# Transformer block with gated delta heads, stick-breaking heads and modulated FFN

A Trainium2 kernel in Tile, and a series of changes to it. Each change is traced through the code, then its result is given.

The kernel runs one transformer block on [128, 16, 256] data: modulated norms, a projection in four K groups, four pairs of gated delta-rule heads, eight stick-breaking heads, an output projection and a convolutional feed-forward in three groups. Most weights stream through two `raw` buffers, are split into F32R high and low parts, and are multiplied by `mm3` into PSUM tiles of tag `m`; the other PSUM tiles have tags `g` and `s`. `Plan` records every instruction with its operand boxes, and `schedule` places the ops greedily by `prio` under data preds and tag slots. `pin` then turns each engine's order, and the order of slot claims across engines, into NoSync edges. Semaphores, the order of accesses within a PSUM bank and the slots themselves come from Tile, so the pinned order has to be one that Tile can follow.

## The inputs

The reference program's inputs, by name, type and shape:

~~~text
x: float32 [1, 256, 2048]
c: float32 [1, 2048]
w_ada: float32 [1, 2048, 12288]
b_ada: float32 [1, 12288]
norm1: float32 [1, 2048]
w_in: float32 [1, 2048, 7184]
conv_qkv: float32 [1, 4, 3072]
a_log: float32 [1, 8]
dt_bias: float32 [1, 8]
gdn_norm: float32 [1, 128]
sb_q_norm: float32 [1, 128]
sb_k_norm: float32 [1, 128]
w_out: float32 [1, 2048, 2048]
norm2: float32 [1, 2048]
w_up: float32 [1, 2048, 11264]
conv_ffn: float32 [1, 3, 5632]
w_down: float32 [1, 5632, 2048]
~~~

## The kernel

This version passes the check below.

~~~python
import math
from contextlib import contextmanager
import concourse.bass as bass
import concourse.tile as tile
from concourse import mybir
F32 = mybir.dt.float32
F32R = mybir.dt.float32r
I32 = mybir.dt.int32
U8 = mybir.dt.uint8
AF = mybir.ActivationFunctionType
ALU = mybir.AluOpType
P = 128
T = 256
D = 2048
KT = D // P
HD = 128
NH = 8
NPR = NH // 2
CH = 64
DFF = 5632
FT = DFF // P
EPS = 1e-6
KGROUPS = [4, 4, 4, 4]
NATIVE = [(4, 20), (4, 20), (4, 20), ()]
FGROUPS = [16, 16, 12]
SPW = 1024
BIAS = {}
TABLES = {"silu": "silu_and_others", "el": "natural_log_exp_and_others"}
SHIFT1, SCALE1, GATE1, SHIFT2, SCALE2, GATE2 = (16 * i for i in range(6))
C_ID, C_ONE, C_TRI, C_NEG, C_ADD, C_CHM, C_I16 = 0, 128, 256, 384, 512, 640, 896
C_W = 1152
V_BADA, V_N1, V_N2, V_CQ, V_GN, V_SQ, V_SK, V_CF, V_AL, V_DT = (
    0, 96, 112, 128, 224, 225, 226, 227, 359, 360)
V_W = 361
class Op:
    def __init__(self, i, eng, bias):
        self.i, self.eng, self.bias = i, eng, bias
        self.ins, self.dur, self.preds, self.succs, self.uses = [], 0.0, set(), [], set()
        self.prio = self.ready = self.start = self.end = 0.0
class Plan:
    LAT = 0.2
    def __init__(self, tc):
        self.tc, self.ops, self.hist, self.tiles = tc, [], {}, {}
        self.open, self.grouped, self.label = None, False, ""
    @staticmethod
    def region(ap):
        t = ap.tensor
        if not hasattr(t, "tag_meta"):
            return t.name, None, (0, 1, 0, 1)
        dims = [(int(s), int(c)) for s, c in ap.ap]
        row = math.prod(int(s) for s in list(t.shape)[1:])
        if getattr(t, "name", "").startswith("scr"):
            return t.name, t, (0, 1, 0, 1)
        p0, lo = divmod(int(ap.offset), row)
        hi = lo + sum((c - 1) * abs(s) for s, c in dims[1:]) + 1
        return t.name, t, (p0, p0 + dims[0][1], lo, hi)
    def add(self, eng, ins, dur, reads, writes, after=()):
        op = self.open
        if op is None:
            op = Op(len(self.ops), eng, BIAS.get(self.label, 0.0))
            self.ops.append(op)
            if self.grouped:
                self.open = op
        assert op.eng == eng
        op.ins.append(ins)
        op.dur += dur
        op.preds.update(a.i for a in after)
        for write, aps in ((False, reads), (True, writes)):
            for ap in aps:
                name, t, box = self.region(ap)
                if t is not None and "_ps_" in t.tag and eng != "PE":
                    write, box = True, (0, P, 0, 512)
                if t is not None:
                    if name not in self.tiles:
                        self.tiles[name] = (t.tag, int(t.tag_meta.bufs))
                    op.uses.add(name)
                elif not name.startswith("scr"):
                    continue
                keep = []
                for j, w, b in self.hist.get(name, ()):
                    if b[0] < box[1] and box[0] < b[1] and b[2] < box[3] and box[2] < b[3] and (w or write):
                        op.preds.add(j)
                        if write and b[0] >= box[0] and b[1] <= box[1] and b[2] >= box[2] and b[3] <= box[3]:
                            continue
                    keep.append((j, w, b))
                keep.append((op.i, write, box))
                self.hist[name] = keep
        op.preds.discard(op.i)
        return op
    @contextmanager
    def group(self):
        outer, self.grouped = self.grouped, True
        yield
        if not outer:
            self.grouped, self.open = False, None
    @contextmanager
    def named(self, label):
        old, self.label = self.label, label
        yield
        self.label = old
    def schedule(self):
        ops = self.ops
        for o in ops:
            for j in o.preds:
                ops[j].succs.append(o.i)
        for o in reversed(ops):
            o.prio = o.dur + self.LAT + max((ops[s].prio for s in o.succs), default=0.0)
            if o.eng == "SP":
                o.prio += 2.0
        queue, slots, left, freed, taken, granted_at = {}, {}, {}, {}, {}, {}
        for name, (tag, bufs) in self.tiles.items():
            queue.setdefault(tag, []).append(name)
            slots.setdefault(tag, [None] * bufs)
            left[name], freed[name] = 0, 0.0
        for o in ops:
            for name in o.uses:
                left[name] += 1
        granted = {tag: [] for tag in queue}
        engines = ("PE", "DVE", "ACT", "POOL", "SP")
        clock, issue, dma = dict.fromkeys(engines, 0.0), {e: [] for e in engines}, 0.0
        need = [len(o.preds) for o in ops]
        cand = {e: {o.i for o in ops if o.eng == e and not need[o.i]} for e in engines}
        def free(tag):
            best = None
            for k, name in enumerate(slots[tag]):
                if name is None or not left[name]:
                    t = 0.0 if name is None else freed[name]
                    if best is None or t < best[0]:
                        best = (t, k)
            return best
        def earliest(o):
            t = max(clock[o.eng], o.ready)
            for name in o.uses:
                if name in taken:
                    t = max(t, granted_at[name])
                    continue
                tag = self.tiles[name][0]
                if queue[tag][len(granted[tag])] != name:
                    return None
                f = free(tag)
                if f is None:
                    return None
                t = max(t, f[0])
            return t
        for _ in range(len(ops)):
            pick = None
            for e in engines:
                can = [(t, i) for i in cand[e] if (t := earliest(ops[i])) is not None]
                if not can:
                    continue
                limit = min(can)[0] + 0.05
                t, i = max((x for x in can if x[0] <= limit), key=lambda x: ops[x[1]].prio + ops[x[1]].bias)
                if pick is None or t < pick[0]:
                    pick = (t, i)
            if pick is None:
                raise RuntimeError("no instruction can be placed: " + str([(e, len(c)) for e, c in cand.items()]))
            t, i = pick
            o = ops[i]
            e = o.eng
            cand[e].discard(i)
            for name in o.uses:
                if name in taken:
                    continue
                tag = self.tiles[name][0]
                granted_at[name], k = free(tag)
                slots[tag][k] = name
                granted[tag].append(name)
                taken[name] = o
            o.start = t
            if e == "SP":
                dma = max(t + 1.3, dma) + o.dur
                o.end, clock[e] = dma + 0.6, t + 0.45
            else:
                clock[e] = t + o.dur
                o.end = clock[e] + self.LAT
            for name in o.uses:
                left[name] -= 1
                freed[name] = max(freed[name], o.end)
            for k in o.succs:
                need[k] -= 1
                ops[k].ready = max(ops[k].ready, o.end if ops[k].eng != e or e == "SP" else clock[e] + 0.03)
                if not need[k]:
                    cand[ops[k].eng].add(k)
            issue[e].append(o)
        return issue, [[taken[name] for name in v] for v in granted.values()]
    def pin(self):
        issue, granted = self.schedule()
        print("plan", max(o.end for o in self.ops), {e: round(sum(o.dur for o in v), 1) for e, v in issue.items()})
        info = mybir.DependencyInfo(mybir.DependencyClass.NoSync, mybir.DependencyReason.DATA)
        def edge(a, b):
            self.tc.add_manual_dep(a, b.name, info, reason="issue order")
        for line in issue.values():
            line = [ins for o in line for ins in o.ins]
            for a, b in zip(line, line[1:]):
                edge(b, a)
        for line in granted:
            for a, b in zip(line, line[1:]):
                if a is not b and a.eng != b.eng:
                    edge(b.ins[0], a.ins[0])
class Engine:
    def __init__(self, plan, eng, name):
        self.plan, self.eng, self.name = plan, eng, name
    def __getattr__(self, method):
        fn = getattr(self.eng, method)
        def call(*a, after=(), **k):
            r = fn(*a, **k)
            named = [k[x] for x in ("bias", "scale") if hasattr(k.get(x), "tensor")]
            aps = [x for x in a if hasattr(x, "tensor")]
            writes, reads = aps[:1], aps[1:] + named
            if "accum_out" in k:
                writes.append(k["accum_out"])
            if method == "copy_predicated":
                reads.append(aps[0])
            return self.plan.add(self.name, r.ins, self.cost(method, aps, named), reads, writes, after)
        return call
    def cost(self, method, aps, named):
        if not aps:
            return 1.28
        n = math.prod(int(c) for _, c in list(aps[0].ap)[1:])
        if self.name == "PE":
            if method == "transpose":
                return 0.11
            m = math.prod(int(c) for _, c in list(aps[2].ap)[1:])
            return m / 2400 + 0.0025 if aps[1].dtype == F32R else max(0.215, m / 600 + 0.01)
        if self.name == "SP":
            big = max(math.prod(int(c) for _, c in x.ap) for x in aps)
            return max(0.06, big * 4 / 360e3)
        if self.name == "ACT":
            return 0.833e-3 * n + 0.094 + 0.093 * len(named)
        if self.name == "DVE":
            fast = method in ("tensor_copy", "memset", "tensor_scalar")
            return (0.55e-3 if fast else 1.0417e-3) * n + 0.068 + 0.06 * any(x.shape[-1] == 1 for x in aps[1:])
        return 1.0e-3 * n + 0.1
def trunk(tc, xT, cvec, wada, wg, wba, wsb, wout, wup, wdown, cst, msk, vecs, out):
    nc = tc.nc
    plan = Plan(tc)
    act, dve, pe, pool, sp = (Engine(plan, e, n) for e, n in (
        (nc.scalar, "ACT"), (nc.vector, "DVE"), (nc.tensor, "PE"), (nc.gpsimd, "POOL"), (nc.sync, "SP")))
    sb_cm = tc.tile_pool(name="sb", bufs=1)
    ps_cm = tc.tile_pool(name="ps", bufs=1, space=bass.MemoryType.PSUM)
    dr_cm = tc.tile_pool(name="dr", bufs=1, space=bass.MemoryType.DRAM)
    with sb_cm as sb, ps_cm as ps_, dr_cm as dr:
        body(tc, plan, act, dve, pe, pool, sp, sb, ps_, dr,
             xT, cvec, wada, wg, wba, wsb, wout, wup, wdown, cst, msk, vecs, out)
        plan.pin()
def body(tc, plan, act, dve, pe, pool, sp, sb, ps_, dr,
         xT, cvec, wada, wg, wba, wsb, wout, wup, wdown, cst, msk, vecs, out):
    def keep(name, shape, dt=F32):
        return sb.tile(shape, dt, name=name)
    BUFS = {"raw": 2, "ada": 2, "whi": 3, "wlo": 3, "kq": 4, "v": 4, "z": 4, "rr": 1, "tall": 1, "big": 1,
            "u": 1, "dec": 1, "kbg": 1, "kdec": 2, "vb": 1, "R": 2, "wT": 1, "Pt": 2, "vn": 2, "S": 2,
            "ob": 8, "xq": 2, "xv": 1, "vt": 2, "r": 1, "L": 1, "s": 1, "a": 1}
    def tmp(name, tag, shape, dt=F32):
        return sb.tile(shape, dt, name=name, tag=tag, bufs=BUFS[tag])
    def gps(name):
        return ps_.tile([P, 512], F32, name=name, tag="g", bufs=3)
    def sps(name):
        return ps_.tile([P, 512], F32, name=name, tag="s", bufs=2)
    def mps():
        return ps_.tile([P, T], F32, name="mps", tag="m", bufs=3)
    tabs = {"silu": [], "el": []}
    def use_tables(kind):
        other = "silu" if kind == "el" else "el"
        tabs["load"] = act.preload_act_table_set(TABLES[kind], after=tabs[other])
        tabs[other], tabs[kind] = [], []
    def expln(*a, **k):
        tabs["el"].append(act.activation(*a, after=[tabs["load"]], **k))
    def silu(y, x):
        tabs["silu"].append(act.activation(y, x, AF.Silu, after=[tabs["load"]]))
    c_sb = keep("c_sb", [P, C_W])
    m_sb = keep("m_sb", [P, 2, CH], U8)
    v_sb = keep("v_sb", [P, V_W])
    sc_b = keep("sc_b", [P, D])
    sp.dma_start(sc_b, cvec.partition_broadcast(P))
    sp.dma_start(v_sb, vecs)
    sp.dma_start(c_sb, cst)
    use_tables("silu")
    silu(sc_b, sc_b)
    use_tables("el")
    ident = c_sb[:, C_ID:C_ID + P]
    ones = c_sb[:, C_ONE:C_ONE + P]
    tri = c_sb[:, C_TRI:C_TRI + P]
    negones = c_sb[:, C_NEG:C_NEG + P]
    addm = c_sb[:, C_ADD:C_ADD + P]
    chm = c_sb[:, C_CHM:C_CHM + T]
    kc = keep("kc", [P, 4])
    for i, v in enumerate((EPS, 1.0, -0.5 * math.log(HD), 0.0)):
        dve.memset(kc[:, i:i + 1], v)
    eps_c, one_c, lsc_c, zero_c = (kc[:, i:i + 1] for i in range(4))
    def rsqrt(dst, src, mean):
        expln(dst, src, AF.Ln, bias=eps_c, scale=mean)
        expln(dst, dst, AF.Exp, bias=zero_c, scale=-0.5)
    mod = keep("mod", [P, 96])
    parts = keep("parts", [P, 96, 2])
    count = {"ada": 0, "split": 0}
    def ada(f0, n, tags=("ada",)):
        with plan.named("ada"):
            for f in range(f0, f0 + n):
                for j in range(2):
                    s = slice(j * 1024, (j + 1) * 1024)
                    raw = tmp("rawa", tags[count["ada"] % len(tags)], [P, 1024])
                    count["ada"] += 1
                    sp.dma_start(raw, wada[f, :, s])
                    dve.scalar_tensor_tensor(raw, raw, 1.0, sc_b[:, s], ALU.mult, ALU.mult,
                                             accum_out=parts[:, f, j:j + 1])
            m = mod[:, f0:f0 + n]
            dve.tensor_tensor(m, parts[:, f0:f0 + n, 0], parts[:, f0:f0 + n, 1], ALU.add)
            dve.tensor_tensor(m, m, v_sb[:, V_BADA + f0:V_BADA + f0 + n], ALU.add)
    def load(src, n, native=False, tags=(("whi", "wlo"),)):
        with plan.named("w"):
            raw = tmp("raw", "raw", [P, D])
            dst = raw[:, :n]
            sp.dma_start(dst if len(src.shape) == 2 else dst.rearrange("p (a b) -> p a b", a=src.shape[1]), src)
            if native:
                return raw
            wt = []
            for c in range(0, n, SPW):
                e = min(n, c + SPW)
                ht, lt = tags[count["split"] % len(tags)]
                count["split"] += 1
                hi, lo = tmp("whi", ht, [P, SPW], F32R), tmp("wlo", lt, [P, SPW], F32R)
                act.copy(hi[:, :e - c], raw[:, c:e])
                dve.tensor_tensor(lo[:, :e - c], raw[:, c:e], hi[:, :e - c].bitcast(F32), ALU.subtract)
                wt.append((hi, lo))
            return wt
    def mm3(ps, wt, c0, xh, xl, first, last, w=P):
        hi, lo = wt[c0 // SPW]
        c0 = c0 % SPW
        a, b = hi[:, c0:c0 + w], lo[:, c0:c0 + w]
        with plan.group():
            pe.matmul(ps, a, xh, start=first, stop=False)
            pe.matmul(ps, a, xl, start=False, stop=False)
            pe.matmul(ps, b, xh, start=False, stop=last)
    hh = [keep(f"hh{k}", [P, T], F32R) for k in range(KT)]
    hl = [keep(f"hl{k}", [P, T], F32R) for k in range(KT)]
    xs = tmp("xs", "big", [P, KT, T])
    for k4 in range(4):
        sp.dma_start(xs[:, 4 * k4:4 * k4 + 4], xT[:, 4 * k4:4 * k4 + 4])
    ssq = gps("ssq")
    r1 = tmp("r1", "Pt", [P, T])
    for k4 in range(4):
        sq = tmp("sq", "kq", [P, 4, T])
        act.activation(sq, xs[:, 4 * k4:4 * k4 + 4], AF.Square)
        with plan.group():
            for k in range(4):
                pe.matmul(ssq[:, :T], ones, sq[:, k], start=(k4 == 0 and k == 0), stop=(k4 == 3 and k == 3))
    rsqrt(r1, ssq[:, :T], 1.0 / D)
    for k4 in range(4):
        dve.tensor_tensor(xs[:, 4 * k4:4 * k4 + 4], xs[:, 4 * k4:4 * k4 + 4],
                          r1.unsqueeze(1).broadcast_to([P, 4, T]), ALU.mult)
    mraw = tmp("mraw", "xv", [P, 2, CH], I32)
    sp.dma_start(mraw, msk)
    pool.tensor_copy(m_sb, mraw)
    akq = [tmp(f"akq{p}", "kq", [P, 2, 2, T]) for p in range(NPR)]
    av = [tmp(f"av{p}", "v", [P, 2, T]) for p in range(NPR)]
    az = [tmp(f"az{p}", "z", [P, 2, T]) for p in range(NPR)]
    aba = keep("aba", [64, T])
    def gdst(m):
        h, i = m // 4, m % 4
        p, j = h // 2, h % 2
        return (akq[p][:, j, 1], akq[p][:, j, 0], av[p][:, j], az[p][:, j])[i]
    def spill(dst, ps, g):
        if g == 0:
            act.copy(dst, ps)
        else:
            dve.tensor_tensor(dst, dst, ps, ALU.add)
    atags = ("ada", "ada", "rr", "tall")
    k0 = 0
    for g, kn in enumerate(KGROUPS):
        ada(SCALE1 + k0, kn, atags)
        ada(SHIFT1 + k0, kn, atags)
        a1 = keep(f"a1_{g}", [P, kn])
        dve.scalar_tensor_tensor(a1, mod[:, SCALE1 + k0:SCALE1 + k0 + kn], 1.0,
                                 v_sb[:, V_N1 + k0:V_N1 + k0 + kn], ALU.add, ALU.mult)
        for k in range(kn):
            hf = xs[:, k0 + k]
            act.activation(hf, hf, AF.Identity, bias=mod[:, SHIFT1 + k0 + k:SHIFT1 + k0 + k + 1],
                           scale=a1[:, k:k + 1])
            act.copy(hh[k0 + k], hf)
            dve.tensor_tensor(hl[k0 + k], hf, hh[k0 + k].bitcast(F32), ALU.subtract)
        wt = load(wba[:, k0 * 64:(k0 + kn) * 64], kn * 64)
        ps = mps()
        for k in range(kn):
            mm3(ps[:64], wt, k * 64, hh[k0 + k], hl[k0 + k], k == 0, k == kn - 1, w=64)
        spill(aba, ps[:64], g)
        mb = min(8, 16 // kn)
        for m0 in range(0, 32, mb):
            mn = min(mb, 32 - m0)
            native = m0 in NATIVE[g]
            wt = load(wg[m0:m0 + mn, :, k0 * P:(k0 + kn) * P].rearrange("m p k -> p m k"), mn * kn * P, native)
            for m in range(mn):
                ps = mps()
                for k in range(kn):
                    c0 = (m * kn + k) * P
                    if native:
                        pe.matmul(ps, wt[:, c0:c0 + P], xs[:, k0 + k], start=k == 0, stop=k == kn - 1)
                    else:
                        mm3(ps, wt, c0, hh[k0 + k], hl[k0 + k], k == 0, k == kn - 1)
                spill(gdst(m0 + m), ps, g)
        k0 += kn
    use_tables("silu")
    for p in range(NPR):
        ykq = tmp("ykq", "rr" if p % 2 else "tall", [P, 2, 2, T])
        yv = tmp("yv", "u" if p % 2 else "dec", [P, 2, T])
        with plan.named("conv"):
            for j in range(2):
                for i, (dst, src) in enumerate(((ykq[:, j, 1], akq[p][:, j, 1]), (ykq[:, j, 0], akq[p][:, j, 0]),
                                                (yv[:, j], av[p][:, j]))):
                    o = V_CQ + 4 * (8 * i + 2 * p + j)
                    act.activation(dst, src, AF.Copy, scale=v_sb[:, o + 3:o + 4])
                    for s in range(1, 4):
                        dve.scalar_tensor_tensor(dst[:, s:], src[:, :T - s], v_sb[:, o + 3 - s:o + 4 - s],
                                                 dst[:, s:], ALU.mult, ALU.add)
        silu(akq[p], ykq)
        silu(av[p], yv)
        silu(az[p], az[p])
    use_tables("el")
    vt = tmp("vt", "rr", [64, 4, T])
    y, t, g_r, dg = (vt[:, i] for i in range(4))
    bg = keep("bg", [64, T])
    nea = keep("nea", [64, 1])
    dve.memset(bg, 0.0)
    dve.memset(dg, 0.0)
    expln(nea, v_sb[:64, V_AL:V_AL + 1], AF.Exp)
    dve.tensor_scalar(y, aba, v_sb[:64, V_DT:V_DT + 1], None, ALU.add)
    act.activation(t, y, AF.Abs)
    expln(t, t, AF.Exp, scale=-1.0)
    expln(t, t, AF.Ln, bias=one_c[:64], scale=1.0)
    R8 = slice(32, 40)
    dve.scalar_tensor_tensor(g_r[:8], y[:8], 0.0, t[:8], ALU.min, ALU.subtract)
    expln(bg[:8], g_r[:8], AF.Exp)
    dve.scalar_tensor_tensor(g_r[R8], y[R8], 0.0, t[R8], ALU.max, ALU.add)
    dve.tensor_scalar(g_r[R8], g_r[R8], nea[R8], -1.0, ALU.mult, ALU.mult)
    dve.tensor_tensor_scan(bg[R8], chm[R8], g_r[R8], 0.0, ALU.mult, ALU.add)
    glast = bg[R8].rearrange("p (c i) -> p c i", i=CH)[:, :, CH - 1:CH].broadcast_to([8, 4, CH])
    dve.tensor_tensor(dg[R8].rearrange("p (c i) -> p c i", i=CH), glast,
                      bg[R8].rearrange("p (c i) -> p c i", i=CH), ALU.subtract)
    pt = gps("pt")
    ptv = pt[:, :256].rearrange("p (a b c) -> p a b c", a=2, b=2)
    with plan.group():
        for b in range(2):
            pe.transpose(ptv[:, 0, b], bg[:, b * P:(b + 1) * P], ident[:64, :64])
            pe.transpose(ptv[:, 1, b], dg[:, b * P:(b + 1) * P], ident[:64, :64])
    cols = keep("cols", [P, 5, NH, 2])
    beta_c, nbeta_c, gc_c, bg_c, kd_c = (cols[:, i] for i in range(5))
    for b in range(2):
        dve.tensor_copy(beta_c[:, :, b], ptv[:, 0, b, 0:8])
        dve.tensor_copy(gc_c[:, :, b], ptv[:, 0, b, 32:40])
        expln(kd_c[:, :, b], ptv[:, 1, b, 32:40], AF.Exp)
    dve.tensor_scalar(nbeta_c, beta_c, -1.0, None, ALU.mult)
    expln(bg_c, gc_c, AF.Exp)
    dve.tensor_tensor(bg_c, bg_c, beta_c, ALU.mult)
    oh, ol = [None] * 16, [None] * 16
    egls = [keep(f"egl{p}", [P, 2, 4]) for p in range(NPR)]
    AA = tmp("AA", "big", [P, 16, 2, P])
    Tall = tmp("Tall", "tall", [P, 16, CH])
    def gdn_pre(p):
        ykq, egl = akq[p], egls[p]
        rr = tmp("rr", "rr", [P, 2, 2, T])
        act.activation(rr, ykq, AF.Square)
        for j in range(2):
            ps = gps("psn")
            pe.matmul(ps, ones, rr[:, j].rearrange("p a t -> p (a t)"), start=True, stop=True)
            expln(rr[:, j].rearrange("p a t -> p (a t)"), ps, AF.Ln, bias=eps_c, scale=1.0)
        expln(rr[:, :, 0], rr[:, :, 0], AF.Exp, bias=zero_c, scale=-0.5)
        expln(rr[:, :, 1], rr[:, :, 1], AF.Exp, bias=lsc_c, scale=-0.5)
        dve.tensor_tensor(ykq, ykq, rr, ALU.mult)
        psG = gps("psG")
        with plan.group():
            for j in range(2):
                h = 2 * p + j
                pe.matmul(psG[:, j * T:(j + 1) * T], ident[:64, 32 + h:33 + h].broadcast_to([64, P]), bg,
                          start=True, stop=True)
        eG = tmp("eG", "u", [P, 2, T])
        expln(eG, psG.rearrange("p (j t) -> p j t", j=2), AF.Exp)
        dve.tensor_copy(egl, eG[:, :, CH - 1::CH])
        dec = tmp("dec", "dec", [P, 2, 2, P])
        with plan.group():
            for j in range(2):
                for b in range(2):
                    dve.scalar_tensor_tensor(dec[:, j, b], psG[:, j * T + b * P:j * T + (b + 1) * P],
                                             gc_c[:, 2 * p + j, b:b + 1], addm, ALU.subtract, ALU.add)
        expln(dec, dec, AF.Exp)
        for j in range(2):
            ps = gps("pskq")
            psv = ps.rearrange("p (b a i) -> p b a i", b=2, a=2)
            with plan.group():
                for b in range(2):
                    s = slice(b * P, (b + 1) * P)
                    pe.matmul(psv[:, b], ykq[:, j, 0, s], ykq[:, j, :, s], start=True, stop=True)
            dve.tensor_tensor(AA[:, 4 * p + 2 * j:4 * p + 2 * j + 2], psv,
                              dec[:, j].unsqueeze(2).broadcast_to([P, 2, 2, P]), ALU.mult)
        dve.tensor_tensor(ykq[:, :, 1], ykq[:, :, 1], eG, ALU.mult)
    def gdn_base():
        dA, dB, dX = (dr.tile([P, n], F32, name=f"scr{i}") for i, n in enumerate((256, 16, 256)))
        Ll = tmp("Ll", "Pt", [P, 16, 16])
        bl = keep("bl", [P, 16])
        X = tmp("X", "S", [P, 16, 16])
        w_ = tmp("w_", "Pt", [P, 256])
        pool.memset(Tall, 0.0)
        sp.dma_start(dB.rearrange("p k -> (p k)").rearrange("(h t) -> h t", h=8), bg[:8])
        sp.dma_start(bl, dB.rearrange("p k -> (p k)").rearrange("(h b q i) -> q h b i", h=8, b=2, q=8))
        dAv = dA.rearrange("(q m) (j i) -> q j m i", q=8, j=16)
        for q in range(8):
            s = slice(16 * q, 16 * q + 16)
            sp.dma_start(dAv[q], AA[s, :, 0, s])
        sp.dma_start(Ll, dA.rearrange("p (j i) -> p j i", j=16))
        act.copy(X, c_sb[:, C_I16:C_I16 + 256].rearrange("p (i c) -> p i c", i=16))
        with plan.group():
            dve.scalar_tensor_tensor(Ll, Ll, -1.0, bl.unsqueeze(1).broadcast_to([P, 16, 16]), ALU.mult, ALU.mult)
            for j in range(15):
                w, c = 15 - j, j + 1
                tt = w_[:, :w * c].rearrange("p (i c) -> p i c", i=w)
                dve.tensor_tensor(tt, Ll[:, j, j + 1:].unsqueeze(2).broadcast_to([P, w, c]),
                                  X[:, j, :c].unsqueeze(1).broadcast_to([P, w, c]), ALU.mult)
                dve.tensor_tensor(X[:, j + 1:, :c], X[:, j + 1:, :c], tt, ALU.add)
        sp.dma_start(dX.rearrange("p (i c) -> p i c", i=16), X)
        dXv = dX.rearrange("(q m) (i c) -> q i m c", q=8, i=16)
        for q in range(8):
            sp.dma_start(Tall[16 * q:16 * q + 16, :, 16 * (q % 4):16 * (q % 4) + 16], dXv[q])
    def gdn_post(p):
        ykq, yv, egl = akq[p], av[p], egls[p]
        kbg = tmp("kbg", "kbg", [P, 4, P])
        kdec = tmp("kdec", "kdec", [P, 4, P])
        vb = tmp("vb", "vb", [P, 4, P])
        cs = slice(2 * p, 2 * p + 2)
        def colb(c, w=P):
            return c[:, cs].rearrange("p h b -> p (h b)").unsqueeze(2).broadcast_to([P, 4, w])
        for src, dsts in ((lambda j, s: ykq[:, j, 0, s], ((kbg, bg_c), (kdec, kd_c))),
                          (lambda j, s: yv[:, j, s], ((vb, beta_c),))):
            ps = gps("pst")
            with plan.group():
                for n in range(4):
                    pe.transpose(ps[:, n * P:(n + 1) * P], src(n // 2, slice((n % 2) * P, (n % 2 + 1) * P)), ident)
            for dst, c in dsts:
                dve.tensor_tensor(dst, ps.rearrange("p (n d) -> p n d", n=4), colb(c), ALU.mult)
        Tst = Tall[:, 4 * p:4 * p + 4]
        R = tmp("R", "R", [P, 4, P])
        pool.memset(R, 0.0)
        for st in range(3):
            if st > 0:
                psP = gps("psP")
                psPv = psP[:, :256].rearrange("p (n i) -> p n i", n=4)
                with plan.group():
                    for n in range(4):
                        pe.matmul(psPv[:, n], AA[:, 4 * p + n, 0], Tst[:, n], start=True, stop=True)
                Pt = tmp("Pt", "Pt", [P, 4, CH])
                dve.tensor_tensor(Pt, psPv, colb(nbeta_c, CH), ALU.mult)
                psQ = gps("psQ")
                Q = psQ[:, :256].rearrange("p (n i) -> p n i", n=4)
                with plan.group():
                    for n in range(4):
                        pe.matmul(Q[:, n], R[:, n], Pt[:, n], start=True, stop=True)
                dve.copy_predicated(Tst, m_sb[:, st - 1].unsqueeze(1).broadcast_to([P, 4, CH]), Q)
            psR = gps("psR")
            psRv = psR.rearrange("p (n i) -> p n i", n=4)
            with plan.group():
                for n in range(4):
                    pe.transpose(psRv[:CH, n], Tst[:, n], ident)
            act.copy(R[:CH, :, :CH], psRv[:CH, :, :CH])
            act.copy(R[CH:, :, CH:], psRv[:CH, :, CH:])
        u = tmp("u", "u", [P, 4, P])
        wT = tmp("wT", "wT", [P, 4, P])
        psU, psW = gps("psU"), gps("psW")
        with plan.group():
            for n in range(4):
                pe.matmul(psU[:, n * P:(n + 1) * P], R[:, n], vb[:, n], start=True, stop=True)
        act.copy(u, psU.rearrange("p (n i) -> p n i", n=4))
        with plan.group():
            for n in range(4):
                pe.matmul(psW[:, n * P:(n + 1) * P], kbg[:, n], R[:, n], start=True, stop=True)
        act.copy(wT, psW.rearrange("p (n i) -> p n i", n=4))
        o = tmp("o", "v", [P, 2, T])
        S = None
        uv = u.rearrange("p (j b) d -> p j b d", b=2)
        for c in range(4):
            b, p0 = c // 2, CH * (c % 2)
            pr = slice(p0, p0 + CH)
            if c == 0:
                vn = uv[:, :, 0]
            else:
                vn = tmp("vn", "vn", [P, 2, P])
                ps = gps("psws")
                with plan.group():
                    for j in range(2):
                        pe.matmul(ps[pr, j * P:(j + 1) * P], wT[:, 2 * j + b, pr], S[:, j], start=True, stop=True)
                dve.tensor_tensor(vn[pr], uv[pr, :, b], ps[pr, :256].rearrange("p (j d) -> p j d", j=2),
                                  ALU.subtract)
            if c < 3:
                ps = gps("pss")
                with plan.group():
                    for j in range(2):
                        pe.matmul(ps[:, j * P:(j + 1) * P], kdec[pr, 2 * j + b], vn[pr, j], start=True, stop=True)
                Sn = tmp("S", "S", [P, 2, P])
                if c == 0:
                    act.copy(Sn, ps[:, :256].rearrange("p (j d) -> p j d", j=2))
                else:
                    with plan.group():
                        for j in range(2):
                            dve.scalar_tensor_tensor(Sn[:, j], S[:, j], egl[:, j, c:c + 1],
                                                     ps[:, j * P:(j + 1) * P], ALU.mult, ALU.add)
            ps = gps("pso")
            with plan.group():
                for j in range(2):
                    dst = ps[:, j * CH:(j + 1) * CH]
                    if c > 0:
                        pe.matmul(dst, S[:, j], ykq[:, j, 1, c * CH:(c + 1) * CH], start=True, stop=False)
                    pe.matmul(dst, vn[pr, j], AA[pr, 4 * p + 2 * j + b, 1, pr], start=(c == 0), stop=True)
            act.copy(o[:, :, c * CH:(c + 1) * CH], ps[:, :2 * CH].rearrange("p (j t) -> p j t", j=2))
            S = Sn
        r = tmp("r_o", "dec", [P, 2, T])
        act.activation(r, o, AF.Square)
        ps = gps("psr")
        pe.matmul(ps, ones, r.rearrange("p j t -> p (j t)"), start=True, stop=True)
        rsqrt(r.rearrange("p j t -> p (j t)"), ps, 1.0 / HD)
        dve.scalar_tensor_tensor(r, o, v_sb[:, V_GN:V_GN + 1], r, ALU.mult, ALU.mult)
        dve.tensor_tensor(r, r, az[p], ALU.mult)
        both = tmp(f"ohl{p}", "kq", [P, 2, 2, T], F32R)
        act.copy(both[:, 0], r)
        dve.tensor_tensor(both[:, 1], r, both[:, 0].bitcast(F32), ALU.subtract)
        for j in range(2):
            oh[2 * p + j], ol[2 * p + j] = both[:, 0, j], both[:, 1, j]
    with plan.named("gdn"):
        for p in range(NPR):
            gdn_pre(p)
        gdn_base()
        for p in range(NPR):
            gdn_post(p)
    for b in (GATE1, SCALE2, SHIFT2):
        for i in range(4):
            ada(b + 4 * i, 4)
    def sb_head(h):
        xq = tmp("xq", "xq", [P, 2, T])
        xv = tmp("xv", "xv", [P, T])
        r = tmp("r", "r", [P, 2, T])
        for i in range(3):
            wt = load(wsb[3 * h + i], D)
            ps = mps()
            for k in range(KT):
                mm3(ps, wt, k * P, hh[k], hl[k], k == 0, k == KT - 1)
            if i < 2:
                act.activation(r[:, i], ps, AF.Square)
                act.activation(xq[:, i], ps, AF.Copy, scale=v_sb[:, V_SQ + i:V_SQ + i + 1])
            else:
                act.copy(xv, ps)
        ps = sps("psr")
        pe.matmul(ps, ones, r.rearrange("p j t -> p (j t)"), start=True, stop=True)
        expln(r.rearrange("p j t -> p (j t)"), ps, AF.Ln, bias=eps_c, scale=1.0 / HD)
        expln(r[:, 0], r[:, 0], AF.Exp, bias=lsc_c, scale=-0.5)
        expln(r[:, 1], r[:, 1], AF.Exp, bias=zero_c, scale=-0.5)
        dve.tensor_tensor(xq, xq, r, ALU.mult)
        psv = sps("psvt")
        with plan.group():
            for b in range(2):
                pe.transpose(psv[:, b * P:(b + 1) * P], xv[:, b * P:(b + 1) * P], ident)
        vt_ = tmp("vt_", "vt", [P, 2, P])
        act.copy(vt_, psv[:, :256].rearrange("p (b d) -> p b d", b=2))
        psz = sps("psz")
        z = psz[:, :384]
        with plan.group():
            pe.matmul(psz[:, 0:256], xq[:, 1, 0:P], xq[:, 0], start=True, stop=True)
            pe.matmul(psz[:, 256:384], xq[:, 1, P:T], xq[:, 0, P:T], start=True, stop=True)
        L = tmp("L", "L", [P, 3, P])
        Lf = L.rearrange("p a t -> p (a t)")
        act.activation(Lf, z, AF.Abs)
        expln(Lf, Lf, AF.Exp, scale=-1.0)
        expln(Lf, Lf, AF.Ln, bias=one_c, scale=1.0)
        s = tmp("s", "s", [P, 3, P])
        dve.scalar_tensor_tensor(s.rearrange("p a t -> p (a t)"), z, 0.0, Lf, ALU.max, ALU.add)
        sd = s[:, 0:3:2]
        pool.affine_select(sd, sd, compare_op=ALU.is_gt, fill=0.0, base=0, pattern=[[0, 2], [1, P]],
                           channel_multiplier=-1)
        dve.scalar_tensor_tensor(Lf, z, 0.0, Lf, ALU.min, ALU.subtract)
        psc = sps("psc")
        with plan.group():
            pe.matmul(psc[:, P:2 * P], tri, s[:, 1], start=True, stop=False)
            pe.matmul(psc[:, P:2 * P], negones, s[:, 2], start=False, stop=True)
            pe.matmul(psc[:, 0:P], tri, s[:, 0], start=True, stop=True)
            pe.matmul(psc[:, 2 * P:3 * P], tri, s[:, 2], start=True, stop=True)
        dve.tensor_tensor(Lf, Lf, psc[:, :384], ALU.add)
        a = tmp("a", "a", [P, 3, P])
        expln(a, L, AF.Exp)
        ad = a[:, 0:3:2]
        pool.affine_select(ad, ad, compare_op=ALU.is_gt, fill=0.0, base=0, pattern=[[0, 2], [1, P]],
                           channel_multiplier=-1)
        pso = sps("psob")
        with plan.group():
            pe.matmul(pso[:, 0:P], vt_[:, 0], a[:, 0], start=True, stop=True)
            pe.matmul(pso[:, P:T], vt_[:, 0], a[:, 1], start=True, stop=False)
            pe.matmul(pso[:, P:T], vt_[:, 1], a[:, 2], start=False, stop=True)
        both = tmp(f"obl{h}", "ob", [P, 2, T], F32R)
        act.copy(both[:, 0], pso[:, :T])
        dve.tensor_tensor(both[:, 1], pso[:, :T], both[:, 0].bitcast(F32), ALU.subtract)
        oh[8 + h], ol[8 + h] = both[:, 0], both[:, 1]
    with plan.named("sb"):
        for h in range(NH):
            sb_head(h)
    xo = tmp("xo", "big", [P, KT, T])
    for k4 in range(4):
        sp.dma_start(xo[:, 4 * k4:4 * k4 + 4], xT[:, 4 * k4:4 * k4 + 4])
    sacc = tmp("sacc", "xv", [P, T])
    for m in range(16):
        wt = load(wout[m], D)
        ps = mps()
        for k in range(KT):
            mm3(ps, wt, k * P, oh[k], ol[k], k == 0, k == KT - 1)
        dve.scalar_tensor_tensor(xo[:, m], ps, mod[:, GATE1 + m:GATE1 + m + 1], xo[:, m], ALU.mult, ALU.add)
        if m == 0:
            act.activation(sacc, xo[:, m], AF.Square)
        else:
            sq = tmp("sq2", "vn", [P, T])
            act.activation(sq, xo[:, m], AF.Square)
            dve.tensor_tensor(sacc, sacc, sq, ALU.add)
    ps = gps("psr2")
    pe.matmul(ps[:, :T], ones, sacc, start=True, stop=True)
    r2 = tmp("r2", "r", [P, T])
    rsqrt(r2, ps[:, :T], 1.0 / D)
    a2 = keep("a2", [P, 16])
    dve.scalar_tensor_tensor(a2, mod[:, SCALE2:SCALE2 + 16], 1.0, v_sb[:, V_N2:V_N2 + 16], ALU.add, ALU.mult)
    for k in range(KT):
        hf = tmp("hf2", "S", [P, T])
        sh = mod[:, SHIFT2 + k:SHIFT2 + k + 1]
        dve.scalar_tensor_tensor(hf, xo[:, k], a2[:, k:k + 1], r2, ALU.mult, ALU.mult)
        act.activation(hh[k], hf, AF.Identity, bias=sh, scale=1.0)
        dve.scalar_tensor_tensor(hl[k], hf, sh, hh[k].bitcast(F32), ALU.add, ALU.subtract)
    use_tables("silu")
    for i in range(4):
        ada(GATE2 + 4 * i, 4)
    ftags = ["ob"] * 8 + ["v"] * 4 + ["z"] * 4 + ["R"] * 2 + ["kdec"] * 2 + ["u", "dec", "kbg", "vb", "wT"]
    wtags = (("whi", "wlo"),) * 3 + (("kq", "kq"),) * 2 + (("rr", "tall"),)
    j0 = 0
    for g, fn in enumerate(FGROUPS):
        fh, fl = [], []
        for j in range(j0, j0 + fn):
            pss = []
            for i in range(2):
                wt = load(wup[2 * j + i], D, tags=wtags)
                ps = mps()
                for k in range(KT):
                    mm3(ps, wt, k * P, hh[k], hl[k], k == 0, k == KT - 1)
                pss.append(ps)
            f = tmp("f", "Pt", [P, T])
            o = V_CF + 3 * j
            act.activation(f, pss[0], AF.Copy, scale=v_sb[:, o + 2:o + 3])
            for s in range(1, 3):
                dve.scalar_tensor_tensor(f[:, s:], pss[0][:, :T - s], v_sb[:, o + 2 - s:o + 3 - s], f[:, s:],
                                         ALU.mult, ALU.add)
            silu(f, f)
            dve.tensor_tensor(f, f, pss[1], ALU.mult)
            both = tmp("fhl", ftags[j % len(ftags)], [P, 2, T], F32R)
            act.copy(both[:, 0], f)
            dve.tensor_tensor(both[:, 1], f, both[:, 0].bitcast(F32), ALU.subtract)
            fh.append(both[:, 0])
            fl.append(both[:, 1])
        for m in range(16):
            wt = load(wdown[m, :, j0 * P:(j0 + fn) * P], fn * P, tags=wtags)
            ps = mps()
            for k in range(fn):
                mm3(ps, wt, k * P, fh[k], fl[k], k == 0, k == fn - 1)
            dve.scalar_tensor_tensor(xo[:, m], ps, mod[:, GATE2 + m:GATE2 + m + 1], xo[:, m], ALU.mult, ALU.add)
            if g == len(FGROUPS) - 1:
                sp.dma_start(out[:, m], xo[:, m])
        j0 += fn
def kernel(**inputs):
    import numpy as np
    import concourse.bacc as bacc
    from concourse.bass_utils import run_bass_kernel_spmd
    a = {k: np.asarray(v) for k, v in inputs.items()}
    f32 = np.float32
    def mtiles(w):
        k, n = w.shape
        return np.ascontiguousarray(w.reshape(k // P, P, n // P, P).transpose(2, 1, 0, 3).reshape(n // P, P, k))
    def colv(v):
        return v.reshape(-1, P).T
    w_in = a["w_in"][0]
    order = []
    for h in range(NH):
        for base in (0, 1024, 2048, 3072):
            order.append(w_in[:, base + h * HD:base + (h + 1) * HD])
    wg = mtiles(np.concatenate(order, 1))
    order = []
    for h in range(NH):
        for base in (4112, 5136, 6160):
            order.append(w_in[:, base + h * HD:base + (h + 1) * HD])
    wsb = mtiles(np.concatenate(order, 1))
    wba = np.zeros((D, 64), f32)
    wba[:, 0:8] = w_in[:, 4096:4104]
    wba[:, 32:40] = w_in[:, 4104:4112]
    wba = np.ascontiguousarray(wba.reshape(KT, P, 64).transpose(1, 0, 2).reshape(P, KT * 64))
    up = a["w_up"][0]
    wup = np.concatenate([up[:, :DFF].reshape(D, FT, 1, P), up[:, DFF:].reshape(D, FT, 1, P)], 2).reshape(D, 2 * DFF)
    i = np.arange(P)
    cst = np.zeros((P, C_W), f32)
    cst[:, C_ID:C_ID + P] = np.eye(P)
    cst[:, C_ONE:C_ONE + P] = 1.0
    cst[:, C_TRI:C_TRI + P] = np.where(i[:, None] > i[None, :], -1.0, 0.0)
    cst[:, C_NEG:C_NEG + P] = -1.0
    cst[:, C_ADD:C_ADD + P] = np.where((i[:, None] // CH == i[None, :] // CH) & (i[:, None] <= i[None, :]), 0.0, -1e30)
    cst[:, C_I16:C_I16 + 256] = np.eye(16).reshape(1, 256)
    cst[:, C_CHM:C_CHM + T] = (np.arange(T) % CH != 0)
    msk = np.zeros((P, 2, CH), np.int32)
    r, q = i % CH, np.arange(CH)
    for st in range(2):
        s = 16 << st
        m = ((r // s) % 2 == 1)[:, None] & ((q // s)[None, :] == (r // s)[:, None] - 1)
        msk[:, st] = m
    vecs = np.zeros((P, V_W), f32)
    vecs[:, V_BADA:V_BADA + 96] = colv(a["b_ada"][0])
    vecs[:, V_N1:V_N1 + 16] = colv(a["norm1"][0])
    vecs[:, V_N2:V_N2 + 16] = colv(a["norm2"][0])
    vecs[:, V_CQ:V_CQ + 96] = a["conv_qkv"][0].reshape(4, 24, P).transpose(2, 1, 0).reshape(P, 96)
    vecs[:, V_GN] = a["gdn_norm"][0]
    vecs[:, V_SQ] = a["sb_q_norm"][0]
    vecs[:, V_SK] = a["sb_k_norm"][0]
    vecs[:, V_CF:V_CF + 132] = a["conv_ffn"][0].reshape(3, FT, P).transpose(2, 1, 0).reshape(P, 132)
    vecs[32:40, V_AL] = a["a_log"][0]
    vecs[32:40, V_DT] = a["dt_bias"][0]
    arrays = {
        "xT": np.ascontiguousarray(a["x"][0].T.reshape(KT, P, T).transpose(1, 0, 2)),
        "cvec": np.ascontiguousarray(a["c"][0]),
        "wada": np.ascontiguousarray(a["w_ada"][0].T).reshape(96, P, D),
        "wg": wg, "wba": wba, "wsb": wsb,
        "wout": mtiles(a["w_out"][0]), "wup": mtiles(wup), "wdown": mtiles(a["w_down"][0]),
        "cst": cst, "msk": msk, "vecs": vecs,
    }
    nc = bacc.Bacc("TRN2", target_bir_lowering=False, num_devices=1)
    args = [nc.dram_tensor(f"in_{k}_dram", v.shape, mybir.dt.from_np(v.dtype), kind="ExternalInput").ap()
            for k, v in arrays.items()]
    args.append(nc.dram_tensor("out_0_dram", (P, KT, T), F32, kind="ExternalOutput").ap())
    with tile.TileContext(nc) as tc:
        trunk(tc, *args)
    res = run_bass_kernel_spmd(nc, [{f"in_{k}_dram": v for k, v in arrays.items()}], core_ids=[0])
    o = res.results[0]["out_0_dram"]
    return np.ascontiguousarray(o.transpose(2, 1, 0).reshape(1, T, D))
~~~

## The check

Each version is built for the chip and then run in the instruction-level simulator with its race detector on. The run must end, and the outputs must be finite and agree with the reference within bounds. A version can fail by a data race (a PSUM bank conflict among them), a semaphore race, a deadlock, NaN or inf, wrong values, a read of memory that it has not written, or a refusal by the build. The simulator fills memory that was never written with NaN and refuses most reads of bytes that still belong to an earlier tile. Tile gives a tile its slot at its first write; tiles of one tag take their slots in the order in which the code first writes them, while other ready work may be reordered; a deadlock over slots is found when the kernel is built.

## Change 1, to the kernel above

~~~diff
--- before.py
+++ after.py
@@ -65,10 +65,11 @@
         op.ins.append(ins)
         op.dur += dur
         op.preds.update(a.i for a in after)
-        for write, aps in ((False, reads), (True, writes)):
+        for write_, aps in ((False, reads), (True, writes)):
             for ap in aps:
+                write = write_
                 name, t, box = self.region(ap)
-                if t is not None and "_ps_" in t.tag and eng != "PE":
+                if t is not None and "_ps_" in t.tag:
                     write, box = True, (0, P, 0, 512)
                 if t is not None:
                     if name not in self.tiles:
@@ -103,10 +104,6 @@
         for o in ops:
             for j in o.preds:
                 ops[j].succs.append(o.i)
-        for o in reversed(ops):
-            o.prio = o.dur + self.LAT + max((ops[s].prio for s in o.succs), default=0.0)
-            if o.eng == "SP":
-                o.prio += 2.0
         queue, slots, left, freed, taken, granted_at = {}, {}, {}, {}, {}, {}
         for name, (tag, bufs) in self.tiles.items():
             queue.setdefault(tag, []).append(name)
@@ -115,6 +112,15 @@
         for o in ops:
             for name in o.uses:
                 left[name] += 1
+        after = {}
+        for tag, names in queue.items():
+            after.update(zip(names, names[len(slots[tag]):]))
+        chain = dict.fromkeys(self.tiles, 0.0)
+        for o in reversed(ops):
+            behind = [ops[s].prio for s in o.succs] + [chain[after[name]] for name in o.uses if name in after]
+            o.prio = o.dur + self.LAT + max(behind, default=0.0) + 2.0 * (o.eng == "SP")
+            for name in o.uses:
+                chain[name] = max(chain[name], o.prio)
         granted = {tag: [] for tag in queue}
         engines = ("PE", "DVE", "ACT", "POOL", "SP")
         clock, issue, dma = dict.fromkeys(engines, 0.0), {e: [] for e in engines}, 0.0
~~~

The planner now records every PSUM access, the tensor engine's included, as a write of the whole bank, resets `write` for each operand, and adds the waits for tag slots to `prio`. Two things are to be checked: whether the greedy loop in `schedule` can place every op under the new `prio` without stalling on slots, and whether reads recorded after a PSUM operand keep every ordering they need.

`earliest` admits an op only when each new tile heads its tag's `queue` and `free` returns a slot; `prio` only picks among admitted ops. Take the unplaced op traced first. Its `preds` have lower indices, so they are placed, and every tile ahead of its own was claimed by an op traced before it. In code order live tiles fit `bufs`: in `g` (3), `pt` and both `psn` are fully read before `psG` is written; in `big` (1), `xs`, `AA` and `xo` do not overlap. Some op can therefore always be placed, whatever `prio` holds.

In the `wout` loop the recorded reads are `ps`, `mod`, `xo[:, m]`. `ps` sets `write` to True with box `(0, P, 0, 512)`; `write = write_` makes the next two reads again. A read takes every overlapping earlier write as a pred, and a later write takes the read, so among overlapping accesses only read-read pairs outside PSUM go unordered. PSUM accesses still chain in traced order, as Tile orders a bank. Every pinned edge thus runs along one placement order that also satisfies Tile's dependencies.

Verdict: it passes the check.

Result: the version passed the check.

## Change 2, to the kernel above

~~~diff
--- before.py
+++ after.py
@@ -49,8 +49,6 @@
             return t.name, None, (0, 1, 0, 1)
         dims = [(int(s), int(c)) for s, c in ap.ap]
         row = math.prod(int(s) for s in list(t.shape)[1:])
-        if getattr(t, "name", "").startswith("scr"):
-            return t.name, t, (0, 1, 0, 1)
         p0, lo = divmod(int(ap.offset), row)
         hi = lo + sum((c - 1) * abs(s) for s, c in dims[1:]) + 1
         return t.name, t, (p0, p0 + dims[0][1], lo, hi)
~~~

The change drops the fixed box that `region` returned for the `scr` DRAM tiles, so their accesses get boxes computed from offset, steps and counts. Two things are to be checked: whether the boxes of the rearranged `dB` store and of the load into `bl` overlap, and whether the `Ll` load and the eight `dXv[q]` loads each depend on every store whose bytes they read.

`dB` is [128, 16], so `row` is 16. The store `(h t) -> h t` has steps 256 and 1 with counts 8 and 256 from offset 0: box (0, 8, 0, 256). The load into `bl` has steps 16, 256, 128, 1 with counts 8, 8, 2, 16: box (0, 8, 0, 1936). Both start at (0, 0), so they overlap, and the load takes the store as a pred.

`dA` and `dX` have `row` 256. `dAv[q]` starts at 4096·q, which is row 16q and column 0, and its first dim counts 16: box (16q, 16q+16, 0, 3856). The eight stores have disjoint rows, so none drops another from `hist`. The `Ll` load has box (0, 128, 0, 256), which meets all eight.

The `X` store has that same full box on `dX`, and each `dXv[q]` load has box (16q, 16q+16, 0, 3856) inside its rows, so all eight loads take the store as a pred. Only the stores among themselves lose an order; they write different 16-row blocks. Every read through DRAM stays placed after its writes.

Verdict: it passes the check.

Result: the version passed the check.

## Change 3, to the kernel above

~~~diff
--- before.py
+++ after.py
@@ -68,8 +68,6 @@
         for write, aps in ((False, reads), (True, writes)):
             for ap in aps:
                 name, t, box = self.region(ap)
-                if t is not None and "_ps_" in t.tag and eng != "PE":
-                    write, box = True, (0, P, 0, 512)
                 if t is not None:
                     if name not in self.tiles:
                         self.tiles[name] = (t.tag, int(t.tag_meta.bufs))
~~~

The planner no longer records PSUM accesses by other engines as whole-bank writes; reads stay reads and boxes cover only the range from the first to the last addressed element. Two things are to be checked: whether the pinned order of the `eG` and `dec` reads of `psG` agrees with the same-bank order that Tile enforces, and whether the pinned order of the DVE copies and `kd_c` activations reading `pt` does too.

`psG` is the fifth tile of tag `g` (3 buffers), after `ssq`, `pt` and two `psn`. Its `eG` and `dec` accesses are now plain reads that no pred joins, while Tile keeps `eG` first. That place is never reached, because `psG` gets no slot.

`pt` is read as `beta_c`, `gc_c` (DVE), `kd_c` (ACT) for b = 0, then for b = 1. The Trainium skill's page "PSUM — Partial Sum Buffer" counts two engines' reads of one bank and quadrant as a collision, and Tile keeps such pairs in traced order. In the plan only overlapping `cols` boxes put b = 0 before b = 1. `gc_c` leads through `dec`, `AA` and `gdn_base`, so its `prio` beats `beta_c`; its second copy, 0.03 behind the first, lies inside the 0.05 window.

So `gc_c` of b = 1 is pinned before `beta_c` of b = 0, yet waits for `kd_c` of b = 0, which waits for that `beta_c`. `pt` stays held. ACT meets `kd_c` before the `Ln` reads, so both `psn` stay held. DVE stalls, and `rawa` keeps both `ada` slots.

Verdict: it deadlocks.

Result: the version deadlocked.

~~~text
DeadlockException: Deadlock detected!
Tile rawa_3400 (needed by I-3401, InstDMACopy from kernel.py::204) is waiting for a slot of tag 'ada' of pool 'sb' (bufs=2); all of that tag's slots are held by rawa_3394, rawa_3397.
Tile psG_2547 (needed by I-2548, InstMatmult from kernel.py::204) is waiting for a slot of tag 'g' of pool 'ps' (bufs=3); all of that tag's slots are held by psn_2538, psn_2541, pt_2515.
If the tiles on a line above must be live at the same time, raise bufs= for their tag or give some of them another tag.
  line 828, in kernel: with tile.TileContext(nc) as tc:
~~~

## Change 4, on top of change 2

~~~diff
--- before.py
+++ after.py
@@ -35,7 +35,7 @@
 class Op:
     def __init__(self, i, eng, bias):
         self.i, self.eng, self.bias = i, eng, bias
-        self.ins, self.dur, self.preds, self.succs, self.uses = [], 0.0, set(), [], set()
+        self.ins, self.dur, self.preds, self.succs, self.tiles, self.uses = [], 0.0, set(), [], [], set()
         self.prio = self.ready = self.start = self.end = 0.0
 class Plan:
     LAT = 0.2
@@ -66,11 +66,10 @@
         for write, aps in ((False, reads), (True, writes)):
             for ap in aps:
                 name, t, box = self.region(ap)
-                if t is not None and "_ps_" in t.tag and eng != "PE":
-                    write, box = True, (0, P, 0, 512)
                 if t is not None:
                     if name not in self.tiles:
                         self.tiles[name] = (t.tag, int(t.tag_meta.bufs))
+                        op.tiles.append(name)
                     op.uses.add(name)
                 elif not name.startswith("scr"):
                     continue
@@ -105,7 +104,7 @@
             o.prio = o.dur + self.LAT + max((ops[s].prio for s in o.succs), default=0.0)
             if o.eng == "SP":
                 o.prio += 2.0
-        queue, slots, left, freed, taken, granted_at = {}, {}, {}, {}, {}, {}
+        queue, slots, left, freed, taken = {}, {}, {}, {}, {}
         for name, (tag, bufs) in self.tiles.items():
             queue.setdefault(tag, []).append(name)
             slots.setdefault(tag, [None] * bufs)
@@ -128,10 +127,7 @@
             return best
         def earliest(o):
             t = max(clock[o.eng], o.ready)
-            for name in o.uses:
-                if name in taken:
-                    t = max(t, granted_at[name])
-                    continue
+            for name in o.tiles:
                 tag = self.tiles[name][0]
                 if queue[tag][len(granted[tag])] != name:
                     return None
@@ -156,12 +152,9 @@
             o = ops[i]
             e = o.eng
             cand[e].discard(i)
-            for name in o.uses:
-                if name in taken:
-                    continue
+            for name in o.tiles:
                 tag = self.tiles[name][0]
-                granted_at[name], k = free(tag)
-                slots[tag][k] = name
+                slots[tag][free(tag)[1]] = name
                 granted[tag].append(name)
                 taken[name] = o
             o.start = t
~~~

Slots are now claimed only by the op traced first on a tile, without `granted_at`, and PSUM accesses by other engines lose their whole-bank write record. Two things are to be checked: whether each other op writing part of a tile, such as the later `xo` loads, is placed only after that tile's claim, and whether the pinned reads of `psG` and `pt` follow Tile's same-bank order.

`op.tiles.append(name)` runs only for the op traced first on a tile, so of the four `xo` loads only `k4 = 0` claims. The other three have disjoint boxes, no preds and an empty `op.tiles`; `earliest` returns SP's clock for them from the start. Issue costs 0.45 each. Filling the two `raw` and four `rawa` slots (`ada`, `rr`, `tall`) takes 2.7 µs of issue against about 9 µs of transfers, so SP runs out of claimable loads and takes these three.

They are thereby pinned ahead of most of the 36 `raw` loads of the projection. Tag `big` has one slot, first written in the order `xs`, `AA`, `xo`. The pinned `xo` load waits for `AA` to come and go; `AA` needs `akq`, summed over all four K groups; the remaining `raw` loads stand behind that `xo` load on SP. The circle is closed.

The `pt` reads are a second fault: `gc_c` outranks `beta_c` by `prio`, against the bank's traced order. It is not met, since `pt` needs `aba`, whose later loads also stand behind `xo`.

Verdict: it deadlocks.

Result: the version deadlocked.

~~~text
DeadlockException: Deadlock detected!
  line 821, in kernel: with tile.TileContext(nc) as tc:
~~~
